# Interleaved moving operands for the projection and FFN matmuls, with un-permuting PSUM reads and a rescheduled start of layer 0

A Trainium2 kernel in raw Bass, reviewed for correctness before it was run.

## The reference

~~~python
import jax, jax.numpy as jnp
from jax import lax
import numpy as np
D_MODEL = 2048
BATCH = 1
SEQ = 256
DEPTH = 2
MIX_WIDTH = D_MODEL
HEAD_DIM = 128
ATTN_WIDTH = MIX_WIDTH // 2
N_HEADS = ATTN_WIDTH // HEAD_DIM
POOL_WIDTH = MIX_WIDTH - ATTN_WIDTH
POOL_WINDOWS = (2, 4, 8, 16)
N_POOL_GROUPS = len(POOL_WINDOWS)
POOL_GROUP = POOL_WIDTH // N_POOL_GROUPS
IN_WIDTH = 3 * ATTN_WIDTH + POOL_WIDTH
DILATED_CONFIGS = ((128, 1), (512, 4), (2048, 16))
Q_BLOCK = 64
ROPE_DIM = HEAD_DIM // 4
ROPE_THETA = 500000.0
D_FF = 4 * D_MODEL
EPS = 1e-6
NEG_BIG = -1e30
kernel_name = "hybrid_dilated_attn_multiscale_pool_encoder"
def rms_norm(x, g):
    xf = x.astype(jnp.float32)
    y = xf * lax.rsqrt(jnp.mean(xf * xf, axis=-1, keepdims=True) + EPS)
    return (y * g.astype(jnp.float32)).astype(x.dtype)
def partial_rope(x, positions):
    half = ROPE_DIM // 2
    inv_freq = jnp.power(ROPE_THETA, -jnp.arange(0, ROPE_DIM, 2, dtype=jnp.float32) / ROPE_DIM)
    ang = positions.astype(jnp.float32)[..., None] * inv_freq
    cos = jnp.cos(ang)[:, :, None, :]
    sin = jnp.sin(ang)[:, :, None, :]
    xr = x[..., :ROPE_DIM].astype(jnp.float32)
    x1, x2 = xr[..., :half], xr[..., half:]
    rot = jnp.concatenate([x1 * cos - x2 * sin, x2 * cos + x1 * sin], axis=-1)
    return jnp.concatenate([rot.astype(x.dtype), x[..., ROPE_DIM:]], axis=-1)
def dilated_window_attention(q, k, v, window, dilation):
    B, S, H, Dh = q.shape
    half = window // (2 * dilation)
    L = S // dilation
    nb = -(-L // Q_BLOCK)
    Lp = nb * Q_BLOCK
    kw = Q_BLOCK + 2 * half
    def to_sub(t):
        t = t.reshape(B, L, dilation, H, Dh).transpose(0, 2, 3, 1, 4)
        return jnp.pad(t, ((0, 0), (0, 0), (0, 0), (0, Lp - L), (0, 0)))
    qs, ks, vs = to_sub(q), to_sub(k), to_sub(v)
    qb = qs.reshape(B, dilation, H, nb, Q_BLOCK, Dh) * (Dh ** -0.5)
    pad = ((0, 0), (0, 0), (0, 0), (half, half), (0, 0))
    idx = jnp.arange(nb)[:, None] * Q_BLOCK + jnp.arange(kw)[None, :]
    kb = jnp.take(jnp.pad(ks, pad), idx, axis=3)
    vb = jnp.take(jnp.pad(vs, pad), idx, axis=3)
    s = jnp.einsum('brhnqd,brhnkd->brhnqk', qb, kb).astype(jnp.float32)
    key_pos = idx - half
    q_pos = jnp.arange(nb)[:, None] * Q_BLOCK + jnp.arange(Q_BLOCK)[None, :]
    rel = key_pos[:, None, :] - q_pos[:, :, None]
    valid = (jnp.abs(rel) <= half) & (key_pos[:, None, :] >= 0) & (key_pos[:, None, :] < L)
    s = jnp.where(valid, s, NEG_BIG)
    m = jnp.max(s, axis=-1, keepdims=True)
    p = jnp.exp(s - m)
    den = jnp.sum(p, axis=-1, keepdims=True)
    o = jnp.einsum('brhnqk,brhnkd->brhnqd', p.astype(vb.dtype), vb).astype(jnp.float32) / den
    lse = (m + jnp.log(den))[..., 0]
    o = o.reshape(B, dilation, H, Lp, Dh)[:, :, :, :L].transpose(0, 3, 1, 2, 4).reshape(B, S, H, Dh)
    lse = lse.reshape(B, dilation, H, Lp)[:, :, :, :L].transpose(0, 3, 1, 2).reshape(B, S, H)
    return o, lse
def dilated_mixture_attention(q, k, v):
    outs, lses = [], []
    for window, dilation in DILATED_CONFIGS:
        o, lse = dilated_window_attention(q, k, v, window, dilation)
        outs.append(o)
        lses.append(lse)
    w = jax.nn.softmax(jnp.stack(lses, axis=0), axis=0)
    out = jnp.sum(w[..., None] * jnp.stack(outs, axis=0), axis=0)
    return out.astype(q.dtype)
def multiscale_pool(u, w_pool, pool_scale):
    B, S, _ = u.shape
    uf = u.reshape(B, S, N_POOL_GROUPS, POOL_GROUP).astype(jnp.float32)
    c = jnp.pad(jnp.cumsum(uf, axis=1), ((0, 0), (1, 0), (0, 0), (0, 0)))
    pos = jnp.arange(S)
    outs = []
    for g, win in enumerate(POOL_WINDOWS):
        lo = jnp.clip(pos - win // 2, 0, S)
        hi = jnp.clip(pos + win // 2, 0, S)
        cnt = (hi - lo).astype(jnp.float32)[None, :, None]
        mean = (c[:, hi, g] - c[:, lo, g]) / cnt
        outs.append(mean - uf[:, :, g])
    pooled = jnp.stack(outs, axis=2).astype(u.dtype)
    y = jnp.einsum('bsgc,gcd->bsgd', pooled, w_pool)
    return y.reshape(B, S, POOL_WIDTH) * pool_scale
def hybrid_layer(x, positions, g_mix_pre, w_in, g_attn_out, w_pool, pool_scale, g_pool_out,
                 w_out, g_mix_post, g_ffn_pre, w_up, w_down, g_ffn_post):
    B, S, _ = x.shape
    h = rms_norm(x, g_mix_pre)
    proj = h @ w_in
    q = proj[..., :ATTN_WIDTH].reshape(B, S, N_HEADS, HEAD_DIM)
    k = proj[..., ATTN_WIDTH:2 * ATTN_WIDTH].reshape(B, S, N_HEADS, HEAD_DIM)
    v = proj[..., 2 * ATTN_WIDTH:3 * ATTN_WIDTH].reshape(B, S, N_HEADS, HEAD_DIM)
    u = proj[..., 3 * ATTN_WIDTH:]
    q = partial_rope(q, positions)
    k = partial_rope(k, positions)
    attn = dilated_mixture_attention(q, k, v).reshape(B, S, ATTN_WIDTH)
    pool = multiscale_pool(u, w_pool, pool_scale)
    mixed = jnp.concatenate([rms_norm(attn, g_attn_out), rms_norm(pool, g_pool_out)], axis=-1) @ w_out
    x = x + rms_norm(mixed, g_mix_post)
    f = jnp.square(jax.nn.relu(rms_norm(x, g_ffn_pre) @ w_up)) @ w_down
    return x + rms_norm(f, g_ffn_post)
def setup_inputs(seed: int = 0) -> dict:
    key = jax.random.key(seed)
    ks = jax.random.split(key, 16)
    f32 = jnp.float32
    def gain(k, n):
        return 1.0 + 0.05 * jax.random.normal(k, (DEPTH, n), f32)
    x = jax.random.normal(ks[0], (BATCH, SEQ, D_MODEL), f32)
    positions = jnp.broadcast_to(jnp.arange(SEQ, dtype=jnp.int32), (BATCH, SEQ))
    return {
        "x": x,
        "positions": positions,
        "g_mix_pre": gain(ks[1], D_MODEL),
        "w_in": jax.random.normal(ks[2], (DEPTH, D_MODEL, IN_WIDTH), f32) * D_MODEL ** -0.5,
        "g_attn_out": gain(ks[3], ATTN_WIDTH),
        "w_pool": jax.random.normal(ks[4], (DEPTH, N_POOL_GROUPS, POOL_GROUP, POOL_GROUP), f32) * POOL_GROUP ** -0.5,
        "pool_scale": 1.0 + 0.1 * jax.random.normal(ks[5], (DEPTH, POOL_WIDTH), f32),
        "g_pool_out": gain(ks[6], POOL_WIDTH),
        "w_out": jax.random.normal(ks[7], (DEPTH, MIX_WIDTH, D_MODEL), f32) * MIX_WIDTH ** -0.5,
        "g_mix_post": gain(ks[8], D_MODEL),
        "g_ffn_pre": gain(ks[9], D_MODEL),
        "w_up": jax.random.normal(ks[10], (DEPTH, D_MODEL, D_FF), f32) * D_MODEL ** -0.5,
        "w_down": jax.random.normal(ks[11], (DEPTH, D_FF, D_MODEL), f32) * D_FF ** -0.5,
        "g_ffn_post": gain(ks[12], D_MODEL),
    }
def reference(x, positions, g_mix_pre, w_in, g_attn_out, w_pool, pool_scale, g_pool_out,
              w_out, g_mix_post, g_ffn_pre, w_up, w_down, g_ffn_post):
    for l in range(DEPTH):
        x = hybrid_layer(x, positions, g_mix_pre[l], w_in[l], g_attn_out[l], w_pool[l],
                         pool_scale[l], g_pool_out[l], w_out[l], g_mix_post[l], g_ffn_pre[l],
                         w_up[l], w_down[l], g_ffn_post[l])
    return x
_drawn_inputs = setup_inputs
def setup_inputs(seed=0):
    import zlib
    import numpy as np
    out = dict(_drawn_inputs(seed))
    spreads = {}
    factors = {}
    for name, (base, spread) in spreads.items():
        noise = np.random.default_rng([zlib.crc32(name.encode()), seed]).standard_normal(out[name].shape)
        drawn = base * np.exp(spread * noise) if base else spread * noise
        out[name] = __import__('jax').numpy.asarray(drawn.astype(out[name].dtype))
    for name, factor in factors.items():
        out[name] = (out[name] * factor).astype(out[name].dtype)
    return out
~~~

## The kernel before

This version passed the check below.

Parts that the change does not touch are left out, as marked.

~~~python
import numpy as np
import concourse.bass as bass
from concourse import mybir
F32 = mybir.dt.float32
F32R = mybir.dt.float32r
I32 = mybir.dt.int32
ALU = mybir.AluOpType
ACT = mybir.ActivationFunctionType
AX = mybir.AxisListType
P = 128
D = 2048
SEQ = 256
DEPTH = 2
T = SEQ // P
HALF_W = D // 2
HEADS = HALF_W // 128
WINDOWS = (2, 4, 8, 16)
GROUP = HALF_W // len(WINDOWS)
D_FF = 4 * D
ROPE = 32
THETA = 500000.0
EPS = 1e-6
NEG_BIG = -1e30
CH = 512
KT = D // P
PAIRS = 4
FF_GROUPS = D_FF // D
UNITS_A = 8
CHUNKS = D // CH
HU_B1 = 2 * UNITS_A
HU_B2 = HU_B1 + CHUNKS
HU_F = HU_B2 + CHUNKS
HU_GROUP = 4 * CHUNKS
HU_LAYER = HU_F + FF_GROUPS * HU_GROUP
ACC_B1 = UNITS_A
ACC_B2 = ACC_B1 + CHUNKS
ACC_F = ACC_B2 + CHUNKS
ACC_LAYER = ACC_F + FF_GROUPS * 2 * CHUNKS
TB_QK = 4
TB_H2 = 12
TB_F = 16
TB_LAYER = TB_F + 1
XG_O = 0
XG_LAYER = 4
SQ_B2 = 4
SQ_H2 = 12
SQ_F = 20
SQ_LAYER = 28
RS_X1, RS_P, RS_A, RS_POST1, RS_X2, RS_POST2 = 0, 2, 3, 4, 6, 8
RS_LAYER = 10
COL_X1, COL_P, COL_A, COL_POST1, COL_X2, COL_POST2 = 0, 2, 4, 6, 8, 10
G_MIX, G_FFN, G_ATTN, G_POOL, G_SCALE, G_LAYER = 0, 16, 32, 40, 48, 56
# ... lines 53 to 58 left out
POST_LAYER = 14
POST_SLOT = {(1, 0, 3): 0, (1, 1, 2): 1, (1, 1, 3): 0, (0, 0, 3): 0, (0, 1, 3): 1}
LAST_LAYER = 2
EDGE = max(WINDOWS) // 2
RING = 2 * PAIRS
RAW = PAIRS
XG_SLOTS = 2
T_INIT = POST_LAYER // 2
# ... lines 67 to 69 left out
def build(nc, x_in, positions, g_mix_pre, w_in, g_attn_out, w_pool, pool_scale, g_pool_out,
# ... lines 71 to 145 left out
    acc_pair = [nc.alloc_psum_tensor(f"acc_pair{t}", [P, 2, CH], F32) for t in range(T)]
    acc_bank = [pair[:, 0, :] for pair in acc_pair]
    s_bank = [pair[:, 1, :] for pair in acc_pair]
    t_bank = [nc.alloc_psum_tensor(f"t_bank{n}", [P, CH], F32) for n in range(2)]
    o_bank = nc.alloc_psum_tensor("o_bank", [P, CH], F32)
    ssa_bank = nc.alloc_psum_tensor("ssa_bank", [P, CH], F32)
# ... lines 152 to 182 left out
    rope_step = sem("rope_step")
    s_done, score_ready, max_ready = sem("s_done"), sem("score_ready"), sem("max_ready")
    exp_done, rden_ready, prob_ready = sem("exp_done"), sem("rden_ready"), sem("prob_ready")
    o_done, o_squared, o_summed = sem("o_done"), sem("o_squared"), sem("o_summed")
    ssa_done = sem("ssa_done")
    def h_cols(t):
        return slice(t * P, (t + 1) * P)
    def c_cols(c):
        return slice(c * CH, (c + 1) * CH)
    ld = bass.ds
    def f_out(dst, u, t):
        return dst[:, ld(u * 4, 4), h_cols(t)]
    def f_part(dst, u, b):
        return dst[:, ld(u * 4 + 2 * b, 2), :]
    def h_pair(l, h, i):
        return 2 * (l * 16 + h * 8 + i)
    def result_stands(eng, t, result, hu):
        if t == 0:
            eng.wait_ge(acc_done, result + 1)
        else:
            eng.wait_ge(w_used, RING + PAIRS * hu + PAIRS)
    with nc.Block() as block:
        @block.sync
        def _(sp):
            x_rows = x_in[0].rearrange("(t p) d -> t p d", p=P)
            def load_x(t, c):
                sp.dma_start(x[:, t, c_cols(c)], x_rows[t][:, c_cols(c)]
                             ).then_inc(x_loaded[t * CHUNKS + c], 16)
            def load_half(w, l, row, col, hu, which=range(PAIRS)):
                for p in which:
                    sp.wait_ge(lo_made, hu * PAIRS + p + 1)
                    src = w[ld(l, 1), ld(row + p * 2 * P, 2 * P), ld(col, CH)]
                    sp.dma_start(raw[:, p, :].rearrange("p (k c) -> p k c", k=2),
                                 src.rearrange("a (k p) c -> p (a k) c", p=P)
                                 ).then_inc(raw_loaded[p], 16)
            def load_unit(w, l, row, col, hu):
                load_half(w, l, row, col, hu)
                load_half(w, l, row + HALF_W, col, hu + 1)
# ... lines 221 to 278 left out
            for t in range(T):
                for c in range(CHUNKS):
                    sp.wait_ge(x_ready, 16 * DEPTH + t * CHUNKS + c + 1)
                    sp.dma_start(out_rows[t][:, c_cols(c)], x[:, t, c_cols(c)]).then_inc(stored, 16)
            sp.wait_ge(stored, 16 * T * CHUNKS)
        @block.tensor
        def _(pe):
            def pair(t, p, hu, half, hi, lo, k0, bank, first, last, result):
                slot = half * PAIRS + p
                begin, end = first and p == 0, last and p == PAIRS - 1
                if begin:
                    pe.wait_ge(acc_free[t], result + 1)
                if t == 0:
                    pe.wait_ge(lo_made, hu * PAIRS + p + 1 + RAW)
                for k in range(2):
                    kt = k0 + 2 * p + k
                    xh, xl = hi[:, kt, h_cols(t)], lo[:, kt, h_cols(t)]
                    wh = w_hi[:, slot, c_cols(k)]
                    wl = w_lo[:, slot, c_cols(k)]
                    pe.matmul(bank[:, :], xh, wh, start=begin and k == 0, stop=False)
                    pe.matmul(bank[:, :], xh, wl, start=False, stop=False)
                    mm = pe.matmul(bank[:, :], xl, wh, start=False, stop=end and k == 1)
                if t == 1:
                    mm.then_inc(w_used, 1)
                elif end:
                    mm.then_inc(acc_done, 1)
            def unit(hu, result, hi, lo, before=None):
                for n in range(4):
                    t, half = n // 2, n % 2
                    for p in range(PAIRS):
                        if before is not None:
                            before(n, p)
                        pair(t, p, hu + half, half, hi, lo, 8 * half, acc_bank[t],
                             half == 0, half == 1, result)
            def turned_unit(hu, result, before=None):
                runs = (("high", (0, 1)), ("low", (0, 1, 2, 3)), ("high", (2, 3, 4, 5)),
                        ("low", (4, 5, 6, 7)), ("high", (6, 7)))
                for b in range(2):
                    pe.wait_ge(acc_free[b], result + 1)
                    reached = 0
                    for part, slots in runs:
                        for slot in slots:
                            half, p = slot // PAIRS, slot % PAIRS
                            again = slot < reached
                            if not again:
                                reached = slot + 1
                                if before is not None:
                                    before(2 * b + half, p)
                                if b == 0:
                                    pe.wait_ge(lo_made, (hu + half) * PAIRS + p + 1 + RAW)
                            for m in range(2):
                                for k in range(2):
                                    col = k * CH + (2 * b + m) * P
                                    x_both = h_both[:, 2 * slot + k, :, :]
                                    if part == "high":
                                        mm = pe.matmul(acc_pair[b][:, m, :],
                                                       w_hi[:, slot, col:col + P],
                                                       x_both.rearrange("p s n -> p (s n)"),
                                                       start=(slot, k) == (0, 0),
                                                       stop=(slot, k) == (7, 1))
                                    else:
                                        mm = pe.matmul(acc_pair[b][:, m, 0:SEQ],
                                                       w_lo[:, slot, col:col + P],
                                                       x_both[:, 0, :], start=False, stop=False)
                            if b == 1 and again:
                                mm.then_inc(w_used, 1)
                    if b == 0:
                        mm.then_inc(acc_done, 1)
            def h_turns(l, h, which):
                for i in which:
                    t, c = i // CHUNKS, i % CHUNKS
                    pe.wait_ge(x_ready, l * 16 + 8 * h + i + 1)
                    if i >= 2:
                        pe.wait_ge(h_lo_made, h_pair(l, h, i - 1))
                    for j in range(4):
                        tr = pe.transpose(t_bank[i % 2][:, h_cols(j)],
                                          x[:, t, c * CH + j * P:c * CH + (j + 1) * P],
                                          ident[:, :])
                    tr.then_inc(tb_done[i % 2], 1)
# ... lines 358 to 374 left out
            pe.transpose(s_bank[0][:, 0:2 * KT], rows_mix[:, :], ident[0:2 * KT, 0:2 * KT]
                         ).then_inc(gains_turned, 1)
            def x_turn(t, c):
                pe.wait_ge(x_loaded[t * CHUNKS + c], 16)
                if c == 1:
# ... lines 380 to 382 left out
                for j in range(4):
                    tr = pe.transpose(t_bank[t][:, h_cols(j)],
                                      x[:, t, c * CH + j * P:c * CH + (j + 1) * P], ident[:, :])
                tr.then_inc(tb_done[t], 1)
            def others_turn():
                pe.wait_ge(others_loaded, 16 * 4)
                pe.transpose(s_bank[1][:, 0:5 * KT], rows_others[:, :], ident[0:5 * KT, 0:5 * KT]
                             ).then_inc(gains_turned, 1)
            def first_slot(t, k):
                mm = pe.matmul(acc_bank[t][:, :], h_f[:, t, k, :], raw[:, 0, c_cols(k)],
                               start=k == 0, stop=False)
                if (t, k) == (1, 1):
                    mm.then_inc(raw_used, 1)
            def first_pair(t, s):
                half, p = s // PAIRS, s % PAIRS
                pe.wait_ge(h_lo_made, 2 * (2 * (s // 2) + t) + s % 2 + 1)
                pair(t, p, half, half, h_hi, h_lo, 8 * half, acc_bank[t], False, s == RING - 1, 0)
            x_turn(0, 0)
            idle_turns(6)
            for t in range(T):
                pe.wait_ge(acc_free[t], 1)
            pe.wait_ge(raw_loaded[0], 16)
            pe.wait_ge(h_f_ready, 1)
            first_slot(0, 0)
            x_turn(1, 0)
            first_slot(0, 1)
            pe.wait_ge(h_f_ready, 2)
            first_slot(1, 0)
            first_slot(1, 1)
            pe.sem_inc(w_used, 1)
            first_pair(0, 1)
            x_turn(0, 1)
            first_pair(1, 1)
            x_turn(1, 1)
            for c in range(1, CHUNKS):
                if c == 3:
                    others_turn()
                for t in range(T):
                    first_pair(t, 2 * c)
                    first_pair(t, 2 * c + 1)
                    if c < CHUNKS - 1:
                        x_turn(t, c + 1)
            for l in range(DEPTH):
                hu0 = l * HU_LAYER
# ... lines 427 to 430 left out
                def spread_rstd(n, p):
                    if (n, p) == (0, 2):
                        pe.wait_ge(rstd_ready, T + l * RS_LAYER + RS_X1 + T)
                        for t in range(T):
                            mm = pe.matmul(o_bank[:, h_cols(t)],
                                           rstd[:, COL_X1 + t:COL_X1 + t + 1].to_broadcast([P, P]),
                                           ident[:, :], start=True, stop=True)
                        mm.then_inc(row_done, 1)
                turned_unit(hu0 + 2, a0 + 1)
                turned_unit(hu0 + 4, a0 + 2, spread_rstd)
                with pe.Fori(3, 6) as u:
                    unit(hu0 + u * 2, a0 + u, h_hi, h_lo)
                def pool_out(g):
# ... lines 444 to 446 left out
                    for m in range(2):
                        for ct in range(2):
                            mm = pe.matmul(s_bank[g % 2][:, m * SEQ:(m + 1) * SEQ],
                                           w_pool_s[:, 2 * g + ct, m * P:(m + 1) * P],
                                           pooled_t[:, 2 * g + ct, :], start=ct == 0, stop=ct == 1)
                    mm.then_inc(y_done, 1)
                def sum_y():
                    pe.wait_ge(y_summed, l * 4 + 4)
                    for t in range(T):
                        for m in range(2):
                            mm = pe.matmul(ssa_bank[:, T + t:T + t + 1],
                                           y_sum[:, m * SEQ + t * P:m * SEQ + (t + 1) * P],
                                           ones[:, :], start=m == 0, stop=m == 1)
                    mm.then_inc(ssy_done, 1)
                def turn_qk(c):
                    if c == 0:
# ... lines 463 to 473 left out
                def scores(c):
                    for e in range(2):
# ... lines 476 to 480 left out
                        for t in range(T):
                            mm = pe.matmul(s_bank[e][:, t * SEQ:(t + 1) * SEQ],
                                           qk_t[:, e, h_cols(t)], qk_t[:, e, SEQ:2 * SEQ],
                                           start=True, stop=True)
                        mm.then_inc(s_done, 1)
                def turn_probs(c):
                    for e in range(2):
# ... lines 488 to 495 left out
                def mix_values(c):
# ... lines 497 to 502 left out
                    for e in range(2):
                        h = 2 * c + e
                        pe.wait_ge(tb_free[e], l * 8 + 2 * c + 2)
                        for kt in range(T):
                            mm = pe.matmul(o_bank[:, e * SEQ:(e + 1) * SEQ],
                                           proj[:, 6 + h // 4, kt, h_cols(h % 4)],
                                           probs_t[:, e, kt, :], start=kt == 0, stop=kt == 1)
                    mm.then_inc(o_done, 1)
                def with_v0(n, p):
                    if (n, p) == (0, 2):
# ... lines 513 to 541 left out
                for c0 in range(0, CHUNKS, 2):
                    for t in range(T):
                        for c in (c0, c0 + 1):
                            for p in range(PAIRS):
# ... lines 546 to 552 left out
                                if (c, t, p) == (0, 0, 0):
                                    pe.wait_ge(o_summed, l * 4 + 4)
                                    for tt in range(T):
                                        for e in range(2):
                                            o = e * SEQ + tt * P
                                            mm = pe.matmul(ssa_bank[:, tt:tt + 1],
                                                           o_sqsum[:, o:o + P], ones[:, :],
                                                           start=e == 0, stop=e == 1)
                                    mm.then_inc(ssa_done, 1)
                                if (c, t, p) == (2, 1, 3):
                                    h_turns(l, 1, (0, 1))
# ... lines 564 to 605 left out
        def _(act):
            def split_hi(hu, half, which=range(PAIRS)):
                for p in which:
                    act.wait_ge(raw_loaded[p], hu * 16 + 16)
                    act.wait_ge(w_used, hu * PAIRS + p + 1)
                    act.copy(w_hi[:, half * PAIRS + p, :], raw[:, p, :]).then_inc(hi_made, 1)
            def h_hi_pair(bank, g, dst):
                for n in range(2):
                    for j in (2 * n, 2 * n + 1):
                        hi = act.mul(dst[:, j, :], bank[:, h_cols(j)],
                                     gain[:, g + j:g + j + 1])
                    hi.then_inc(h_hi_made, 1)
            def stationary_hi(i, dst, slot, k):
                act.wait_ge(xg_ready, i + 1)
                act.copy(dst, xg[:, slot, :].rearrange("p (k n) -> p k n", k=k)).then_inc(st_hi, 1)
            def h_chunks(l, h, which):
                for i in which:
                    t, c = i // CHUNKS, i % CHUNKS
                    act.wait_ge(tb_done[i % 2], l * TB_LAYER + (0, TB_H2)[h] + i // 2 + 1)
                    h_hi_pair(t_bank[i % 2], (G_MIX, G_FFN)[h] + 4 * c,
                              h_hi[:, 4 * c:4 * c + 4, h_cols(t)])
            def h_squares(l, h, t, which=range(CHUNKS)):
                for c in which:
                    i = t * CHUNKS + c
                    if l or h:
                        act.wait_ge(x_ready, l * 16 + 8 * h + i + 1)
                    else:
                        act.wait_ge(x_loaded[i], 16)
                    if h or i:
                        act.wait_ge(sq_done, l * SQ_LAYER + (0, SQ_H2)[h] + i)
                    act.activation(junk[:, :], x[:, t, c_cols(c)], ACT.Square,
                                   accum_out=ss_x[:, t, c:c + 1]).then_inc(sq_done, 1)
            def activate(l, t):
                result_stands(act, t, l * ACC_LAYER + ACC_F, l * HU_LAYER + HU_F + 1)
                act.activation(act_f[:, t, :], acc_bank[t][:, :], ACT.Relu
                               ).then_inc(acc_free[t], 1)
                act.wait_ge(acc_free[t], 1 + l * ACC_LAYER + ACC_F + 1)
                act.activation(act_f[:, t, :], act_f[:, t, :], ACT.Square
                               ).then_inc(f_ready, 1)
            def h_first_unit(l, h, hu):
                split_hi(hu + 1, 1, (1, 2, 3))
                h_chunks(l, h, (4, 5))
                if h:
                    activate(l, 0)
                else:
                    h_squares(l, h, 0, (0, 1))
                h_chunks(l, h, (6, 7))
                if not h:
                    h_squares(l, h, 0, (2, 3))
            def take_proj(l, u, t):
                act.wait_ge(rstd_ready, T + l * RS_LAYER + RS_X1 + t + 1)
                result_stands(act, t, l * ACC_LAYER + u, l * HU_LAYER + u * 2 + 1)
                act.mul(proj_out(u, t), acc_bank[t][:, :], rstd[:, COL_X1 + t:COL_X1 + t + 1]
                        ).then_inc(acc_free[t], 1)
            def proj_out(u, t):
                if isinstance(u, int):
                    return proj[:, max(u, 2), t, :]
                return proj[:, ld(u, 1), t, :].rearrange("p a c -> p (a c)")
            def h_first(t):
                act.wait_ge(h_f_ready, t + 1)
                act.copy(h_hi[:, 0:4, h_cols(t)], h_f[:, t, :, :]).then_inc(h_hi_made, 2)
            def h_chunk(t, c):
                act.wait_ge(tb_done[t], c + 1)
# ... lines 669 to 675 left out
            split_hi(0, 0, (1,))
            h_first(1)
            split_hi(0, 0, (2,))
            act.wait_ge(gain_ready, 1)
            h_chunk(0, 1)
            split_hi(0, 0, (3,))
            h_chunk(1, 1)
            h_squares(0, 0, 0, (0,))
            split_hi(1, 1, (0,))
            h_chunk(0, 2)
            split_hi(1, 1, (1,))
            h_chunk(1, 2)
            h_squares(0, 0, 0, (1, 2))
            split_hi(1, 1, (2,))
            h_chunk(0, 3)
            split_hi(1, 1, (3,))
            h_chunk(1, 3)
            h_squares(0, 0, 0, (3,))
            for l in range(DEPTH):
                hu0 = l * HU_LAYER
                a0 = l * ACC_LAYER
                xg0 = l * XG_LAYER
                if l > 0:
                    h_first_unit(l, 0, hu0)
                split_hi(hu0 + 2, 0, (0, 1))
                take_proj(l, 0, 0)
                split_hi(hu0 + 2, 0, (2, 3))
                split_hi(hu0 + 3, 1)
                take_proj(l, 0, 1)
                split_hi(hu0 + 4, 0)
                split_hi(hu0 + 5, 1)
                act.wait_ge(row_done, l + 1)
                act.copy(rstd_row[:, :], o_bank[:, 0:SEQ]).then_inc(row_ready, 1)
                split_hi(hu0 + 6, 0)
                split_hi(hu0 + 7, 1)
                with act.Fori(3, 6) as u:
# ... lines 712 to 763 left out
                def take_probs_t(c):
                    for e in range(2):
                        act.wait_ge(tb_done[e], l * TB_LAYER + TB_QK + 2 * c + 2)
                        act.copy(probs_t[:, e, :, :],
                                 t_bank[e][:, :].rearrange("p (k n) -> p k n", k=2)
                                 ).then_inc(tb_free[e], 1)
                def take_mix(t, c):
                    act.wait_ge(rstd_ready, T + l * RS_LAYER + RS_P + 1)
                    result_stands(act, t, a0 + ACC_B1 + c, hu0 + HU_B1 + c)
                    act.mul(acc[:, t, c_cols(c)], acc_bank[t][:, :],
                            rstd[:, COL_P + t:COL_P + t + 1]).then_inc(acc_free[t], 1)
                for c in range(CHUNKS):
                    hu = hu0 + HU_B1 + c
                    take_probs_t(c)
                    act.wait_ge(o_done, l * 4 + c + 1)
                    if c > 0:
                        act.wait_ge(o_summed, l * 4 + c)
                    act.activation(o_sq[:, :], o_bank[:, :], ACT.Square).then_inc(o_squared, 1)
                    if c + 1 < CHUNKS:
# ... lines 783 to 793 left out
                def post_square(base, n, result, t, c):
                    act.wait_ge(acc_free[t], 1 + result + 1)
                    act.wait_ge(sq_done, l * SQ_LAYER + base + n)
                    act.activation(junk[:, :], acc[:, t, ld(c * CH, CH)], ACT.Square,
                                   accum_out=ss_post[:, t, ld(c, 1)]).then_inc(sq_done, 1)
                def mix_square(t, c):
                    post_square(SQ_B2, mix_order(t, c), a0 + ACC_B2 + c, t, c)
# ... lines 801 to 874 left out
        def _(dve):
            def split_lo(hu, half, which=range(PAIRS)):
                for p in which:
                    dve.wait_ge(hi_made, hu * PAIRS + p + 1)
                    slot = half * PAIRS + p
                    dve.tensor_tensor(w_lo[:, slot, :], raw[:, p, :],
                                      w_hi[:, slot, :].bitcast(F32), ALU.subtract
                                      ).then_inc(lo_made, 1)
            def scaled(i, slot, bank, g, k):
                dve.wait_ge(st_lo, i + 1)
                dve.tensor_tensor(
# ... lines 886 to 892 left out
            def add_posts(l, h, which):
                for i in which:
# ... lines 895 to 907 left out
                    dve.scalar_tensor_tensor(x[:, t, c_cols(c)], part,
                                             rstd[:, col:col + 1], x[:, t, c_cols(c)],
                                             ALU.mult, ALU.add).then_inc(x_ready, 1)
            def last_gain(l, h, t, result):
                c = CHUNKS - 1
                dve.wait_ge(post_row_loaded, l * 32 + 16 * (2 - h))
                dve.wait_ge(acc_free[t], 1 + result + 1)
                dve.tensor_tensor(xg[:, POST_SLOT[h, t, c], :], acc[:, t, c_cols(c)],
                                  post_row[:, c_cols(c)], ALU.mult).then_inc(last_ready, 1)
            def h_chunks(l, h, which):
                for i in which:
                    t, c = i // CHUNKS, i % CHUNKS
                    g = (G_MIX, G_FFN)[h] + 4 * c
                    for n in range(2):
# ... lines 922 to 928 left out
                        lo.then_inc(h_lo_made, 1)
            def squares(l, which):
                for c in which:
                    if l:
# ... lines 933 to 938 left out
                    dve.scalar_tensor_tensor(xg[:, c % 2, :], part, 1.0, part, ALU.mult, ALU.mult,
                                             accum_out=ss_x[:, 1, c:c + 1]).then_inc(x_squared, 1)
            def mean_x(l, h, t):
                if h or t == 0:
                    dve.wait_ge(sq_done, l * SQ_LAYER + (0, SQ_H2)[h] + 4 + 4 * t)
# ... lines 944 to 962 left out
            dve.memset(ones[:, :], 1.0).then_inc(ones_made, 1)
            dve.memset(rstd[:, :], 1.0).then_inc(setup_done, 1)
            dve.memset(gains_d[:, :, DEPTH, :], 0.0).then_inc(setup_done, 1)
            dve.memset(gains_half[:, :, DEPTH, :], 0.0).then_inc(setup_done, 1)
            dve.wait_ge(gains_turned, 1)
            dve.tensor_copy(gain[:, G_MIX:G_MIX + KT], s_bank[0][:, 0:KT]).then_inc(gain_ready, 1)
            dve.tensor_copy(gains_d[:, 0, 0:DEPTH, :],
                            s_bank[0][:, 0:2 * KT].rearrange("p (l k) -> p l k", l=DEPTH)
# ... lines 971 to 996 left out
            h_first(1)
            split_lo(0, 0, (1,))
            h_first_lo(1)
            split_lo(0, 0, (2,))
            h_chunk(0, 1)
            split_lo(0, 0, (3,))
            h_chunk(1, 1)
            squares(0, (0,))
            split_lo(1, 1, (0,))
            h_chunk(0, 2)
            split_lo(1, 1, (1,))
            h_chunk(1, 2)
            squares(0, (1, 2))
            split_lo(1, 1, (2,))
            h_chunk(0, 3)
            split_lo(1, 1, (3,))
            h_chunk(1, 3)
            squares(0, (3,))
            mean_x(0, 0, 0)
            mean_x(0, 0, 1)
            for n in range(2 * CHUNKS):
                dve.wait_ge(x_loaded[n], 16)
            dve.sem_inc(x_ready, 2 * CHUNKS)
            def other_gains():
                dve.wait_ge(gains_turned, 2)
                half = KT // 2
                for at_col, n, src in ((G_FFN, KT, 0), (G_ATTN, half, 2 * KT)):
                    dve.tensor_copy(gain[:, at_col:at_col + n], s_bank[1][:, src:src + n]
                                    ).then_inc(gain_ready, 1)
                dve.tensor_copy(gains_d[:, 1, 0:DEPTH, :],
                                s_bank[1][:, 0:2 * KT].rearrange("p (l k) -> p l k", l=DEPTH)
                                ).then_inc(gains_ready, 1)
                def half_rows(n):
# ... lines 1030 to 1037 left out
                                gains_half[:, 1:3, 0, :]).then_inc(gain_ready, 1)
                dve.wait_ge(gain_ready, 4)
                dve.wait_ge(setup_done, 3)
            for l in range(DEPTH):
                hu0 = l * HU_LAYER
                a0 = l * ACC_LAYER
                xg0 = l * XG_LAYER
                if l > 0:
                    h_first_unit(l, 0, hu0)
                split_lo(hu0 + 2, 0)
                if l > 0:
                    squares(l, (0, 1))
                else:
                    other_gains()
                split_lo(hu0 + 3, 1, (0,))
                if l > 0:
                    squares(l, (2, 3))
                split_lo(hu0 + 3, 1, (1,))
                if l > 0:
                    mean_x(l, 0, 1)
                split_lo(hu0 + 3, 1, (2, 3))
                steps = [l * 20]
                def u_do(ins):
                    steps[0] += 1
                    ins.then_inc(u_step, 1)
                    dve.wait_ge(u_step, steps[0])
                def turned_u(pos, b):
                    g = 2 * (pos - 1) + b
                    result_stands(dve, b, a0 + pos, hu0 + 2 * pos + 1)
                    dve.tensor_reduce(u_t[:, 2 * g:2 * g + 2, EDGE:EDGE + SEQ],
                                      acc_pair[b][:, :, :].rearrange("p k (s n) -> p k n s", s=2),
                                      AX.X, ALU.add).then_inc(acc_free[b], 1)
                def pool_rows(g):
                    u = u_t[:, 2 * g:2 * g + 2, :]
                    inner = u[:, :, EDGE:EDGE + SEQ]
                    dve.wait_ge(acc_free[g % 2], 1 + a0 + 1 + g // 2 + 1)
                    dve.wait_ge(row_ready, l + 1)
                    u_do(dve.tensor_tensor(inner, inner,
                                           rstd_row[:, None, :].to_broadcast([P, 2, SEQ]), ALU.mult))
                    lo, hi, now = 0, wide_row, u
                    for n in range(g + 1):
# ... lines 1079 to 1146 left out
                dve.tensor_scalar(mean_sq[:, COL_P:COL_P + 2], ssa_bank[:, T:2 * T],
                                  1.0 / HALF_W, EPS, ALU.mult, ALU.add).then_inc(mean_ready, 1)
                def masked_scores(c):
                    for e in range(2):
# ... lines 1151 to 1154 left out
                        dve.scalar_tensor_tensor(
                            probs[:, e].rearrange("p t n -> p (t n)"), s_bank[e][:, :],
                            float(P) ** -0.5, bias[:, :, :].rearrange("p t n -> p (t n)"),
                            ALU.mult, ALU.add).then_inc(score_ready, 1)
                        dve.wait_ge(score_ready, l * HEADS + h + 1)
                        dve.tensor_reduce(neg_max[:, h, :], probs[:, e, :, :], AX.X, ALU.max,
                                          negate=True).then_inc(max_ready, 1)
                def normalised(c):
                    for e in range(2):
# ... lines 1164 to 1169 left out
                        dve.tensor_scalar(probs[:, e, 1, :], probs[:, e, 1, :], rden[:, h, 1:2],
                                          None, ALU.mult).then_inc(prob_ready, 1)
                split_lo(hu0 + 16, 0)
                dve.wait_ge(bias_ready, 1)
# ... lines 1174 to 1176 left out
                for c in range(CHUNKS):
# ... lines 1178 to 1182 left out
                    else:
                        dve.wait_ge(o_summed, l * 4 + c)
                        dve.tensor_tensor(o_sqsum[:, :], o_sqsum[:, :], o_sq[:, :], ALU.add
                                          ).then_inc(o_summed, 1)
                    split_lo(hu + 1, 1 - c % 2, (1,))
                    if c + 1 < CHUNKS:
                        masked_scores(c + 1)
                        normalised(c + 1)
                    split_lo(hu + 1, 1 - c % 2, (2, 3))
                    split_lo(hu + 2, c % 2, (0,))
                split_lo(hu0 + HU_B2 + 1, 1, (1, 2, 3))
                def mixed(t, c):
                    result_stands(dve, t, a0 + ACC_B2 + c, hu0 + HU_B2 + c)
                    dve.scalar_tensor_tensor(acc[:, t, c_cols(c)],
                                             (acc_bank, s_bank)[c % 2][t][:, :],
                                             rstd[:, COL_A + t:COL_A + t + 1],
                                             acc[:, t, c_cols(c)], ALU.mult, ALU.add
                                             ).then_inc(acc_free[t], 1)
                def mean_post(base, n, col, t):
                    dve.wait_ge(sq_done, l * SQ_LAYER + base + n + 1)
                    mean(col + t, ss_post[:, t, :])
                dve.wait_ge(ssa_done, l + 1)
                dve.tensor_scalar(mean_sq[:, COL_A:COL_A + 2], ssa_bank[:, 0:2],
                                  1.0 / HALF_W, EPS, ALU.mult, ALU.add).then_inc(mean_ready, 1)
                dve.wait_ge(rstd_ready, T + l * RS_LAYER + RS_A + 1)
                mixed(0, 0)
# ... lines 1209 to 1229 left out
                    dve.wait_ge(fhi_made, l * 32 + t + 1)
                    dve.tensor_tensor(f_out(f_lo, 0, t),
                                      t_bank[t][:, :].rearrange("p (k n) -> p k n", k=4),
                                      f_out(f_hi, 0, t).bitcast(F32), ALU.subtract
                                      ).then_inc(flo_made, 1)
                def turned_square(g, u, b):
                    result_stands(dve, b, a0 + ACC_F + g * 8 + u,
                                  hu0 + HU_F + g * HU_GROUP + u * 2 + 1)
                    z = act_f[:, b, :].rearrange("p (k n) -> p k n", k=2)
                    dve.tensor_reduce(z, acc_pair[b][:, :, :].rearrange("p k (s n) -> p k n s", s=2),
                                      AX.X, ALU.add).then_inc(acc_free[b], 1)
                    dve.wait_ge(acc_free[b], 1 + a0 + ACC_F + g * 8 + u + 1)
                    dve.scalar_tensor_tensor(z, z, 0.0, z, ALU.max, ALU.mult
                                             ).then_inc(f_ready, 1)
                def turned_lo(g, u, b):
                    dve.wait_ge(fhi_made, l * 32 + g * 8 + u * 2 + b + 1)
                    dve.tensor_tensor(f_part(f_lo, u, b),
                                      act_f[:, b, :].rearrange("p (k n) -> p k n", k=2),
                                      f_part(f_hi, u, b).bitcast(F32), ALU.subtract
                                      ).then_inc(flo_made, 1)
                def down_sum(g, c, t, first):
                    result_stands(dve, t, a0 + ACC_F + g * 8 + CHUNKS + c,
                                  hu0 + HU_F + g * HU_GROUP + 2 * CHUNKS + c * 2 + 1)
                    dst = acc[:, t, ld(c * CH, CH)]
                    over_mean = rstd[:, COL_X2 + t:COL_X2 + t + 1]
                    if first:
                        dve.tensor_scalar(dst, acc_bank[t][:, :], over_mean, None, ALU.mult
                                          ).then_inc(acc_free[t], 1)
                    else:
                        dve.scalar_tensor_tensor(dst, acc_bank[t][:, :], over_mean, dst,
                                                 ALU.mult, ALU.add).then_inc(acc_free[t], 1)
                def group(g, first, last):
                    hu = hu0 + HU_F + g * HU_GROUP
                    def turned_unit(u):
                        turned_square(g, u, 0)
                        split_lo(hu + u * 2 + 2, 0, (0,))
                        turned_lo(g, u, 0)
                        split_lo(hu + u * 2 + 2, 0, (1, 2, 3))
                        split_lo(hu + u * 2 + 3, 1, (0, 1, 2))
# ... lines 1269 to 1318 left out
        def _(pool):
            def stationary_lo(i, hi, lo, slot, k):
                pool.wait_ge(st_hi, i + 1)
                pool.tensor_tensor(lo, xg[:, slot, :].rearrange("p (k n) -> p k n", k=k),
# ... lines 1323 to 1326 left out
            def root(l, rs, col, n=1):
                pool.wait_ge(mean_ready, l * RS_LAYER + rs + 1)
                pool.tensor_tensor(rstd[:, col:col + n], mean_sq[:, col:col + n],
                                   minus_one[:, :] if col in (COL_X2, COL_X2 + 1)
                                   else minus_half[:, 0:n], ALU.pow).then_inc(rstd_ready, 1)
            def post_gain(l, h, t, c):
                pool.wait_ge(sq_done, l * SQ_LAYER + (SQ_F, SQ_B2)[h]
# ... lines 1334 to 1337 left out
            def side_gain(h, t, c, result):
                pool.wait_ge(acc_free[t], 1 + result + 1)
                pool.tensor_tensor(xg[:, POST_SLOT[h, t, c], :], acc[:, t, c_cols(c)],
                                   post_row[:, c_cols(c)], ALU.mult).then_inc(post_ready, 1)
            pool.sem_inc(st_lo, XG_SLOTS)
            pool.sem_inc(rstd_ready, T)
# ... lines 1344 to 1468 left out
_INS = ("x", "positions", "g_mix_pre", "w_in", "g_attn_out", "w_pool", "pool_scale", "g_pool_out",
        "w_out", "g_mix_post", "g_ffn_pre", "w_up", "w_down", "g_ffn_post")
def kernel(**inputs):
# ... lines 1472 to 1475 left out
    for name in _INS:
        a = np.ascontiguousarray(inputs[name])
        arrays[f"in_{name}"] = a
        args.append(nc.dram_tensor(f"in_{name}", a.shape, mybir.dt.from_np(a.dtype),
                                   kind="ExternalInput").ap())
    out = nc.dram_tensor("out", (1, SEQ, D), F32, kind="ExternalOutput").ap()
# ... lines 1482 to 1485 left out
~~~

## The change

Every large matmul now streams its moving operand with the two halves of the row taken alternately (`in_turn`, and `p s (a n) -> p s n a` in `turned_unit`). The PSUM bank then holds columns in interleaved order, and each reader restores the order with `put_back` and `halves` or a wider `tensor_reduce` pattern. The opening of layer 0 is also rescheduled. x transposes go ahead of the first pairs, squares are spread out, and three pieces of half-unit 2 are split before the layer loop, so that PE has its weights sooner.

~~~diff
--- before.py
+++ after.py
@@ -188,8 +188,14 @@
     def h_cols(t):
         return slice(t * P, (t + 1) * P)
     def c_cols(c):
         return slice(c * CH, (c + 1) * CH)
+    def halves(row):
+        return row.rearrange("p (a n) -> p a n", a=2)
+    def in_turn(row):
+        return row.rearrange("p (a n) -> p n a", a=2)
+    def put_back(row):
+        return row.rearrange("p (n a) -> p a n", a=2)
     ld = bass.ds
     def f_out(dst, u, t):
         return dst[:, ld(u * 4, 4), h_cols(t)]
     def f_part(dst, u, b):
@@ -292,10 +298,10 @@
                     pe.wait_ge(lo_made, hu * PAIRS + p + 1 + RAW)
                 for k in range(2):
                     kt = k0 + 2 * p + k
                     xh, xl = hi[:, kt, h_cols(t)], lo[:, kt, h_cols(t)]
-                    wh = w_hi[:, slot, c_cols(k)]
-                    wl = w_lo[:, slot, c_cols(k)]
+                    wh = in_turn(w_hi[:, slot, c_cols(k)])
+                    wl = in_turn(w_lo[:, slot, c_cols(k)])
                     pe.matmul(bank[:, :], xh, wh, start=begin and k == 0, stop=False)
                     pe.matmul(bank[:, :], xh, wl, start=False, stop=False)
                     mm = pe.matmul(bank[:, :], xl, wh, start=False, stop=end and k == 1)
                 if t == 1:
@@ -332,15 +338,17 @@
                                     x_both = h_both[:, 2 * slot + k, :, :]
                                     if part == "high":
                                         mm = pe.matmul(acc_pair[b][:, m, :],
                                                        w_hi[:, slot, col:col + P],
-                                                       x_both.rearrange("p s n -> p (s n)"),
+                                                       x_both.rearrange("p s (a n) -> p s n a", a=2),
                                                        start=(slot, k) == (0, 0),
                                                        stop=(slot, k) == (7, 1))
                                     else:
                                         mm = pe.matmul(acc_pair[b][:, m, 0:SEQ],
                                                        w_lo[:, slot, col:col + P],
-                                                       x_both[:, 0, :], start=False, stop=False)
+                                                       x_both[:, 0, :].rearrange(
+                                                           "p (a n) -> p n a", a=2),
+                                                       start=False, stop=False)
                             if b == 1 and again:
                                 mm.then_inc(w_used, 1)
                     if b == 0:
                         mm.then_inc(acc_done, 1)
@@ -388,9 +396,9 @@
                 pe.wait_ge(others_loaded, 16 * 4)
                 pe.transpose(s_bank[1][:, 0:5 * KT], rows_others[:, :], ident[0:5 * KT, 0:5 * KT]
                              ).then_inc(gains_turned, 1)
             def first_slot(t, k):
-                mm = pe.matmul(acc_bank[t][:, :], h_f[:, t, k, :], raw[:, 0, c_cols(k)],
+                mm = pe.matmul(acc_bank[t][:, :], h_f[:, t, k, :], in_turn(raw[:, 0, c_cols(k)]),
                                start=k == 0, stop=False)
                 if (t, k) == (1, 1):
                     mm.then_inc(raw_used, 1)
             def first_pair(t, s):
@@ -409,12 +417,12 @@
             pe.wait_ge(h_f_ready, 2)
             first_slot(1, 0)
             first_slot(1, 1)
             pe.sem_inc(w_used, 1)
+            x_turn(0, 1)
             first_pair(0, 1)
-            x_turn(0, 1)
+            x_turn(1, 1)
             first_pair(1, 1)
-            x_turn(1, 1)
             for c in range(1, CHUNKS):
                 if c == 3:
                     others_turn()
                 for t in range(T):
@@ -636,9 +644,9 @@
                     act.activation(junk[:, :], x[:, t, c_cols(c)], ACT.Square,
                                    accum_out=ss_x[:, t, c:c + 1]).then_inc(sq_done, 1)
             def activate(l, t):
                 result_stands(act, t, l * ACC_LAYER + ACC_F, l * HU_LAYER + HU_F + 1)
-                act.activation(act_f[:, t, :], acc_bank[t][:, :], ACT.Relu
+                act.activation(halves(act_f[:, t, :]), put_back(acc_bank[t]), ACT.Relu
                                ).then_inc(acc_free[t], 1)
                 act.wait_ge(acc_free[t], 1 + l * ACC_LAYER + ACC_F + 1)
                 act.activation(act_f[:, t, :], act_f[:, t, :], ACT.Square
                                ).then_inc(f_ready, 1)
@@ -654,9 +662,9 @@
                     h_squares(l, h, 0, (2, 3))
             def take_proj(l, u, t):
                 act.wait_ge(rstd_ready, T + l * RS_LAYER + RS_X1 + t + 1)
                 result_stands(act, t, l * ACC_LAYER + u, l * HU_LAYER + u * 2 + 1)
-                act.mul(proj_out(u, t), acc_bank[t][:, :], rstd[:, COL_X1 + t:COL_X1 + t + 1]
+                act.mul(halves(proj_out(u, t)), put_back(acc_bank[t]), rstd[:, COL_X1 + t:COL_X1 + t + 1]
                         ).then_inc(acc_free[t], 1)
             def proj_out(u, t):
                 if isinstance(u, int):
                     return proj[:, max(u, 2), t, :]
@@ -681,26 +689,31 @@
             split_hi(0, 0, (3,))
             h_chunk(1, 1)
             h_squares(0, 0, 0, (0,))
             split_hi(1, 1, (0,))
+            h_squares(0, 0, 0, (1,))
+            split_hi(1, 1, (1,))
             h_chunk(0, 2)
-            split_hi(1, 1, (1,))
+            split_hi(1, 1, (2,))
             h_chunk(1, 2)
-            h_squares(0, 0, 0, (1, 2))
-            split_hi(1, 1, (2,))
+            split_hi(1, 1, (3,))
+            h_squares(0, 0, 0, (2,))
+            split_hi(2, 0, (0,))
             h_chunk(0, 3)
-            split_hi(1, 1, (3,))
+            split_hi(2, 0, (1,))
+            h_squares(0, 0, 0, (3,))
             h_chunk(1, 3)
-            h_squares(0, 0, 0, (3,))
+            split_hi(2, 0, (2,))
             for l in range(DEPTH):
                 hu0 = l * HU_LAYER
                 a0 = l * ACC_LAYER
                 xg0 = l * XG_LAYER
                 if l > 0:
                     h_first_unit(l, 0, hu0)
-                split_hi(hu0 + 2, 0, (0, 1))
+                if l > 0:
+                    split_hi(hu0 + 2, 0, (0, 1))
                 take_proj(l, 0, 0)
-                split_hi(hu0 + 2, 0, (2, 3))
+                split_hi(hu0 + 2, 0, (2, 3) if l else (3,))
                 split_hi(hu0 + 3, 1)
                 take_proj(l, 0, 1)
                 split_hi(hu0 + 4, 0)
                 split_hi(hu0 + 5, 1)
@@ -769,9 +782,9 @@
                                  ).then_inc(tb_free[e], 1)
                 def take_mix(t, c):
                     act.wait_ge(rstd_ready, T + l * RS_LAYER + RS_P + 1)
                     result_stands(act, t, a0 + ACC_B1 + c, hu0 + HU_B1 + c)
-                    act.mul(acc[:, t, c_cols(c)], acc_bank[t][:, :],
+                    act.mul(halves(acc[:, t, c_cols(c)]), put_back(acc_bank[t]),
                             rstd[:, COL_P + t:COL_P + t + 1]).then_inc(acc_free[t], 1)
                 for c in range(CHUNKS):
                     hu = hu0 + HU_B1 + c
                     take_probs_t(c)
@@ -1002,19 +1015,23 @@
             split_lo(0, 0, (3,))
             h_chunk(1, 1)
             squares(0, (0,))
             split_lo(1, 1, (0,))
+            squares(0, (1,))
+            split_lo(1, 1, (1,))
             h_chunk(0, 2)
-            split_lo(1, 1, (1,))
+            split_lo(1, 1, (2,))
             h_chunk(1, 2)
-            squares(0, (1, 2))
-            split_lo(1, 1, (2,))
+            split_lo(1, 1, (3,))
+            squares(0, (2,))
+            split_lo(2, 0, (0,))
             h_chunk(0, 3)
-            split_lo(1, 1, (3,))
+            split_lo(2, 0, (1,))
+            squares(0, (3,))
+            mean_x(0, 0, 1)
             h_chunk(1, 3)
-            squares(0, (3,))
             mean_x(0, 0, 0)
-            mean_x(0, 0, 1)
+            split_lo(2, 0, (2,))
             for n in range(2 * CHUNKS):
                 dve.wait_ge(x_loaded[n], 16)
             dve.sem_inc(x_ready, 2 * CHUNKS)
             def other_gains():
@@ -1043,19 +1060,19 @@
                 a0 = l * ACC_LAYER
                 xg0 = l * XG_LAYER
                 if l > 0:
                     h_first_unit(l, 0, hu0)
-                split_lo(hu0 + 2, 0)
                 if l > 0:
+                    split_lo(hu0 + 2, 0)
                     squares(l, (0, 1))
+                    split_lo(hu0 + 3, 1, (0,))
+                    squares(l, (2, 3))
+                    split_lo(hu0 + 3, 1, (1,))
+                    mean_x(l, 0, 1)
                 else:
+                    split_lo(2, 0, (3,))
+                    split_lo(3, 1, (0, 1))
                     other_gains()
-                split_lo(hu0 + 3, 1, (0,))
-                if l > 0:
-                    squares(l, (2, 3))
-                split_lo(hu0 + 3, 1, (1,))
-                if l > 0:
-                    mean_x(l, 0, 1)
                 split_lo(hu0 + 3, 1, (2, 3))
                 steps = [l * 20]
                 def u_do(ins):
                     steps[0] += 1
@@ -1063,10 +1080,12 @@
                     dve.wait_ge(u_step, steps[0])
                 def turned_u(pos, b):
                     g = 2 * (pos - 1) + b
                     result_stands(dve, b, a0 + pos, hu0 + 2 * pos + 1)
-                    dve.tensor_reduce(u_t[:, 2 * g:2 * g + 2, EDGE:EDGE + SEQ],
-                                      acc_pair[b][:, :, :].rearrange("p k (s n) -> p k n s", s=2),
+                    dve.tensor_reduce(u_t[:, 2 * g:2 * g + 2, EDGE:EDGE + SEQ].rearrange(
+                                          "p k (a n) -> p k a n", a=2),
+                                      acc_pair[b][:, :, :].rearrange("p k (s n a) -> p k a n s",
+                                                                     s=2, a=2),
                                       AX.X, ALU.add).then_inc(acc_free[b], 1)
                 def pool_rows(g):
                     u = u_t[:, 2 * g:2 * g + 2, :]
                     inner = u[:, :, EDGE:EDGE + SEQ]
@@ -1192,12 +1211,12 @@
                     split_lo(hu + 2, c % 2, (0,))
                 split_lo(hu0 + HU_B2 + 1, 1, (1, 2, 3))
                 def mixed(t, c):
                     result_stands(dve, t, a0 + ACC_B2 + c, hu0 + HU_B2 + c)
-                    dve.scalar_tensor_tensor(acc[:, t, c_cols(c)],
-                                             (acc_bank, s_bank)[c % 2][t][:, :],
+                    dst = halves(acc[:, t, c_cols(c)])
+                    dve.scalar_tensor_tensor(dst, put_back((acc_bank, s_bank)[c % 2][t]),
                                              rstd[:, COL_A + t:COL_A + t + 1],
-                                             acc[:, t, c_cols(c)], ALU.mult, ALU.add
+                                             dst, ALU.mult, ALU.add
                                              ).then_inc(acc_free[t], 1)
                 def mean_post(base, n, col, t):
                     dve.wait_ge(sq_done, l * SQ_LAYER + base + n + 1)
                     mean(col + t, ss_post[:, t, :])
@@ -1235,9 +1254,11 @@
                 def turned_square(g, u, b):
                     result_stands(dve, b, a0 + ACC_F + g * 8 + u,
                                   hu0 + HU_F + g * HU_GROUP + u * 2 + 1)
                     z = act_f[:, b, :].rearrange("p (k n) -> p k n", k=2)
-                    dve.tensor_reduce(z, acc_pair[b][:, :, :].rearrange("p k (s n) -> p k n s", s=2),
+                    dve.tensor_reduce(act_f[:, b, :].rearrange("p (k a n) -> p k a n", k=2, a=2),
+                                      acc_pair[b][:, :, :].rearrange("p k (s n a) -> p k a n s",
+                                                                     s=2, a=2),
                                       AX.X, ALU.add).then_inc(acc_free[b], 1)
                     dve.wait_ge(acc_free[b], 1 + a0 + ACC_F + g * 8 + u + 1)
                     dve.scalar_tensor_tensor(z, z, 0.0, z, ALU.max, ALU.mult
                                              ).then_inc(f_ready, 1)
@@ -1249,15 +1270,15 @@
                                       ).then_inc(flo_made, 1)
                 def down_sum(g, c, t, first):
                     result_stands(dve, t, a0 + ACC_F + g * 8 + CHUNKS + c,
                                   hu0 + HU_F + g * HU_GROUP + 2 * CHUNKS + c * 2 + 1)
-                    dst = acc[:, t, ld(c * CH, CH)]
+                    dst = halves(acc[:, t, ld(c * CH, CH)])
                     over_mean = rstd[:, COL_X2 + t:COL_X2 + t + 1]
                     if first:
-                        dve.tensor_scalar(dst, acc_bank[t][:, :], over_mean, None, ALU.mult
+                        dve.tensor_scalar(dst, put_back(acc_bank[t]), over_mean, None, ALU.mult
                                           ).then_inc(acc_free[t], 1)
                     else:
-                        dve.scalar_tensor_tensor(dst, acc_bank[t][:, :], over_mean, dst,
+                        dve.scalar_tensor_tensor(dst, put_back(acc_bank[t]), over_mean, dst,
                                                  ALU.mult, ALU.add).then_inc(acc_free[t], 1)
                 def group(g, first, last):
                     hu = hu0 + HU_F + g * HU_GROUP
                     def turned_unit(u):
~~~

## The check

The check is the build for the chip, then a run in the instruction-level simulator with its race detector on. The run must end, and the outputs must be finite and agree with the reference within bounds. The ways it can end:

A. it passes
B. a data race: two accesses to the same memory (SBUF, PSUM or DRAM) that nothing orders, a PSUM bank conflict among them
C. a semaphore race: a wait that different increments can meet, or an increment or clear that is not ordered with a wait and can change what the wait sees
D. deadlock or hang: instructions wait on each other for ever, whether the build finds the cycle, the simulator stops, or the run times out
E. NaN or inf turns up in an output or on the way
F. wrong values: finite, but they differ from the reference by more than the check allows
G. a read of memory that was never written or still holds another tile's data, or an access out of bounds
H. the build refuses the kernel: no space, an operand or instruction that the hardware rules do not allow, or a check of the builder such as low-precision accumulation
I. the chip stops the program with an error

## The review, before the run

**Permutation.** `in_turn` sends source column a·256+n to bank column 2n+a. `put_back` reads `p (n a) -> p a n` into `halves`, which is the exact inverse.
- All three matmuls in `pair`, plus `first_slot`, use the same order, so they accumulate consistently.
- The visible readers are converted: `take_proj`, `take_mix`, `activate`, `mixed` (including `s_bank`) and `down_sum`.
- In `turned_unit` the high part writes s·256+2n+a. The low part adds into 0:SEQ in the same order. Both reduces read `p k (s n a) -> p k a n s`.

**Shapes.**
- The moving pattern has three free dims (2, 128, 2), 512 elements, into a contiguous 512-column bank.
- The reduce input has four free dims (2, 2, 128, 2), which the SBUF page's 4-D operand layout can hold. The output (2, 2, 128) matches.
- A builder rule on the float32r innermost run (count 2, step 256) remains a small risk.

**Weight ring.**
- `split_hi(2, 0, p)` waits for `w_used` ≥ 9+p. With eight free slots initially, p=0 is met by `pe.sem_inc(w_used, 1)`, p=1 by `first_pair(1, 1)` and p=2 by `first_pair(1, 2)`. None of these needs x chunk 3.
- The raw reload for half-unit 2 waits for the lo of half-unit 1, which is earlier on DVE.
- `hi_made` and `lo_made` still rise in slot order on ACT and DVE. No cycle found.

**x_turn before first_pair.** `x_turn(0, 1)` and `x_turn(1, 1)` follow `pe.wait_ge(h_f_ready, 2)`, so `t_bank` should already be read. `tb_done` and `h_lo_made` keep their order.

**other_gains later.** It still precedes `split_lo(hu0 + 3, 1, (2, 3))`. PE waits for that lo during b=0, before `turned_unit` overwrites `s_bank[1]` in b=1. Safe.

**Squares.** `sq_done` still counts chunks 0 to 3 in order, and ACT issues chunk 3 before `h_chunk(1, 3)`.

**Means: least trusted.** DVE used to run `mean_x(0, 0, 0)` and then `mean_x(0, 0, 1)`. It now runs `mean_x(0, 0, 1)`, `h_chunk(1, 3)`, `mean_x(0, 0, 0)`.
- `mean_ready` is an ordinal count, not a per-column flag. Pool's `root` does `pool.wait_ge(mean_ready, l * RS_LAYER + rs + 1)` and then reads `mean_sq[:, col:col + n]`.
- `RS_X1, RS_P = 0, 2` gives X1 two counts. `take_proj` waits for `rstd_ready` at `T + l * RS_LAYER + RS_X1 + t + 1`, so the first root of a layer must be t=0, released by `mean_ready` = 1.
- Layer 1 confirms the order. The only visible mean there is `mean_x(l, 0, 1)`. The t=0 mean must come earlier, in the hidden `h_first_unit`, because a later one would block ACT in `take_proj`.
- The diff does not touch Pool.

With the swap, `mean_ready` = 1 means that column 1 is written. Pool's t=0 root may then read `mean_sq[:, 0:1]`. DVE has yet to run `h_chunk(1, 3)`, wait for `sq_done` ≥ 4 and write that column. No visible wait orders the Pool read against the DVE write.

`rstd[:, COL_X1]` would come from an unfinished mean, and `take_proj(0, 0, 0)` would scale q with it. If `mean_sq` was never initialised, the value read is NaN, which could surface before the race report. The swap is safe only if a hidden Pool wait happens to cover the second mean.

**Numerics.** The order of summation over k within each output element is unchanged.

Chances: A 0.19, B 0.52, C 0.01, D 0.03, E 0.11, F 0.04, G 0.03, H 0.06, I 0.01.

Forecast: B

## The result

The version read memory that it had not written, or went out of bounds.

~~~text
RuntimeError: Attempt to read data for sbuf tensor mean_sq_94 (id: 51) accessed memory that's uninitialized
~~~

## The repair

A later version passed the same check. Against the failing version:

~~~diff
--- before.py
+++ after.py
@@ -1021,21 +1021,21 @@
             h_chunk(0, 2)
             split_lo(1, 1, (2,))
             h_chunk(1, 2)
             split_lo(1, 1, (3,))
             squares(0, (2,))
             split_lo(2, 0, (0,))
             h_chunk(0, 3)
             split_lo(2, 0, (1,))
             squares(0, (3,))
-            mean_x(0, 0, 1)
             h_chunk(1, 3)
             mean_x(0, 0, 0)
+            mean_x(0, 0, 1)
             split_lo(2, 0, (2,))
             for n in range(2 * CHUNKS):
                 dve.wait_ge(x_loaded[n], 16)
             dve.sem_inc(x_ready, 2 * CHUNKS)
             def other_gains():
                 dve.wait_ge(gains_turned, 2)
                 half = KT // 2
                 for at_col, n, src in ((G_FFN, KT, 0), (G_ATTN, half, 2 * KT)):
                     dve.tensor_copy(gain[:, at_col:at_col + n], s_bank[1][:, src:src + n]
~~~

## Why

The fault is the order of two calls in DVE's opening of layer 0. The version before ran `mean_x(0, 0, 0)` and then `mean_x(0, 0, 1)`. The change runs `mean_x(0, 0, 1)`, then `h_chunk(1, 3)`, then `mean_x(0, 0, 0)`.

The consumer is Pool's `root`. It waits with `pool.wait_ge(mean_ready, l * RS_LAYER + rs + 1)` and then reads `mean_sq[:, col:col + n]`. The semaphore counts how many means are done. It does not say which column was written, so the nth increment must belong to the column that the nth root reads.

For layer 0 the counts are these. `RS_X1, RS_P = 0, 2` gives the x means two counts, and `COL_X1` is 0.
- The root for t=0 has rs = 0, so it waits for `mean_ready` ≥ 1 and reads column 0.
- The root for t=1 has rs = 1, so it waits for 2 and reads column 1.

The Pool call sites and the body of `mean` are left out. The pairing is inferred from `take_proj`, which waits for `rstd_ready` at `T + l * RS_LAYER + RS_X1 + t + 1` and then reads `rstd[:, COL_X1 + t:COL_X1 + t + 1]`.

The events after the change run as follows.
1. DVE's `mean_x(0, 0, 1)` writes column 1 of `mean_sq` and brings `mean_ready` to 1.
2. That satisfies Pool's t=0 root, which reads column 0.
3. DVE still has `h_chunk(1, 3)` ahead of it. After that, `mean_x(0, 0, 0)` waits for `sq_done` ≥ 4 (0 + 0 + 4 + 0).
4. This is the opening of the first layer, so nothing has written column 0 yet. The simulator stops with "Attempt to read data for sbuf tensor mean_sq_94 (id: 51) accessed memory that's uninitialized".

No wait shown orders the read and the later write of column 0 either. The run stopped at the uninitialised read, so no verdict of the race detector was seen.

The repair removes `mean_x(0, 0, 1)` from before `h_chunk(1, 3)` and puts it after `mean_x(0, 0, 0)`. The first increment now follows the write of column 0, and the second follows the write of column 1. Pool's two waits therefore cover the data they guard. This is a cure. It adds no memset and no weaker check, and `mean_sq` is still not filled in advance by any line it touches.

That one moved line is the whole repair. The interleaved matmul operands, `put_back` and `halves`, the wider reduce patterns, the earlier `x_turn` calls, the spread squares and the early splits of half-unit 2 all stay, and the repaired version passes. None of them causes this failure. Keeping `mean_x(0, 0, 0)` after `h_chunk(1, 3)` is also harmless.

The message does not name the reading instruction or the column. Pool's root on column 0 is inferred from the counts and from the repair, which changes nothing else.

## On a chip

By the code, the fault could do harm on a chip: Pool would raise whatever bytes column 0 held to a power, and `take_proj` for t=0 would scale its projection rows by a wrong rstd. The Trainium skill's page "Trainium Architecture — The Big Picture" says engines synchronise only through semaphores, and here the semaphore lets Pool go too early. Whether Pool would read before DVE's write on hardware was not run.

## The review in hindsight

The review named the cause: swapped means, an ordinal `mean_ready`, and Pool's t=0 root released when only column 1 is written. The deciding step was to read `pool.wait_ge(mean_ready, l * RS_LAYER + rs + 1)` as a count and to pair it with `take_proj`'s wait. It then chose B, gave G only 0.03, and the run ended as G.

The step that went wrong is "If `mean_sq` was never initialised, the value read is NaN, which could surface before the race report." It treated a read before the first write as a value that travels on, so the weight went to B and E.

Its own timeline already pointed to G. The swap sits in the opening of layer 0, so the write that Pool overtakes is the first write of column 0 in the whole kernel. A read ahead of a first write is a read of memory never written, and the check can stop at that read. The setup lines shown memset `ones`, `rstd`, `gains_d` and `gains_half`. None shown fills `mean_sq`, though some setup lines are left out.

The rest of the review holds: the repaired version keeps the permutation, the weight ring and the moved transposes, and it passes.

## What to carry to other kernels

When producer steps are reordered, look for every semaphore they raise that is only a count. A consumer that waits for the nth increment and then reads a fixed slot depends on the producers' order, even if each producer is correct alone. If the write that a consumer can overtake is the first to that memory, the simulator may report an uninitialised read, possibly before any race.
